# A change to a kernel

A Trainium2 kernel in raw Bass. Each change is traced through the code before it is run; then its result is given, and at the end why.

## The inputs

From the reference program:

~~~python
D_MODEL = 1024
BATCH = 1
SEQ = 256
DEPTH = 2
CHUNK = 64
N_BRANCH = 4
W_BRANCH = 512
LRU_HEADS = 8
LRU_BLOCK = W_BRANCH // LRU_HEADS
LRU_CONV = 4
LRU_C = 8.0
SWA_HEADS = 8
SWA_KV_HEADS = 2
SWA_HEAD_DIM = W_BRANCH // SWA_HEADS
SWA_WINDOW = 128
SWA_PREV_CHUNKS = SWA_WINDOW // CHUNK - 1
ROPE_THETA = 10000.0
MLSTM_HEADS = 4
MLSTM_HEAD_DIM = W_BRANCH // MLSTM_HEADS
CONV_WIDTH = 31
D_FF = 2816
FFN_RESIDUAL = 0.5
PLE_DIM = 256
N_NORMS = 4
LN_EPS = 1e-5
DEEPNORM_ALPHA = (2 * DEPTH) ** 0.25
DEEPNORM_BETA = (8 * DEPTH) ** -0.25
MASK_VALUE = -1e30
_COLS = (W_BRANCH, W_BRANCH,
         SWA_HEADS * SWA_HEAD_DIM, SWA_KV_HEADS * SWA_HEAD_DIM, SWA_KV_HEADS * SWA_HEAD_DIM,
         W_BRANCH, W_BRANCH, W_BRANCH, W_BRANCH, MLSTM_HEADS, MLSTM_HEADS,
         W_BRANCH, W_BRANCH,
         N_BRANCH * D_MODEL)
SPLIT_POINTS = tuple(int(c) for c in np.cumsum(_COLS)[:-1])
N_IN = int(sum(_COLS))
MLSTM_F_COL = SPLIT_POINTS[9]
~~~

The reference program's inputs, by name, type and shape:

~~~text
x: float32 [1, 256, 1024]
p: float32 [2, 1, 256, 256]
ln_g: float32 [2, 4, 1024]
ln_b: float32 [2, 4, 1024]
ffn_w_in: float32 [2, 2, 1024, 5632]
ffn_w_out: float32 [2, 2, 2816, 1024]
w_in: float32 [2, 1024, 8968]
b_in: float32 [2, 8968]
conv_w: float32 [2, 4, 512]
conv_b: float32 [2, 512]
w_rg: float32 [2, 2, 8, 64, 64]
b_rg: float32 [2, 2, 512]
lru_lambda: float32 [2, 512]
sinks: float32 [2, 8]
dw_w: float32 [2, 31, 512]
dw_b: float32 [2, 512]
cln_g: float32 [2, 512]
cln_b: float32 [2, 512]
w_br: float32 [2, 4, 512, 1024]
w_out: float32 [2, 1024, 1024]
ple_w: float32 [2, 256, 1024]
ple_gate_w: float32 [2, 1024, 1024]
ple_gate_b: float32 [2, 1024]
~~~

## The kernel

This version passes the check below. Parts that the changes do not touch are left out, as marked.

~~~python
from contextlib import ExitStack
import numpy as np
import concourse.bass as bass
from concourse import mybir
F32 = mybir.dt.float32
F32R = mybir.dt.float32r
ALU = mybir.AluOpType
ACT = mybir.ActivationFunctionType
AX_X = mybir.AxisListType.X
P = 128
DEPTH = 2
T = 256
TT = T // P
# ... lines 14 to 17 left out
W = 512
KW = W // P
NB = 4
L = 64
NCH = T // L
# ... lines 23 to 26 left out
ALPHA = float((2 * DEPTH) ** 0.25)
# ... lines 28 to 49 left out
AT_PW = AT_FFN2 + FFN_CHUNKS
AT_PG = AT_PW + 1
CHUNKS = AT_PG + 4
# ... lines 53 to 62 left out
K_ID, K_TRI, K_COS, K_SIN, K_SEL, K_ONE = 0, 128, 256, 512, 768, 896
K_N = K_ONE + 256
# ... lines 65 to 74 left out
def constants():
# ... lines 76 to 83 left out
    for h in range(HEADS_C):
        c[32 * h + h, K_SEL:K_SEL + P] = 1.0
    c[:, K_ONE:] = 1.0
    return c
def build(nc, x, p, ln_g, ln_b, ffn_w_in, ffn_w_out, w_in, b_in, conv_w, conv_b, w_rg, b_rg,
# ... lines 89 to 91 left out
    with ctx:
        def sb(name, shape, dt=F32):
            return ctx.enter_context(nc.sbuf_tensor(name, shape, dt))
        def sem(name):
            return ctx.enter_context(nc.semaphore(name))
        raw = sb("raw", [P, RAWS, SLOT])
        whi = sb("whi", [P, RING, SLOT], F32R)
        wlo = sb("wlo", [P, RING, SLOT], F32R)
        xtok = sb("xtok", [P, TT, D])
        big = sb("big", [P, 2176])
        r = big[:, 0:TT * D].rearrange("p (t d) -> p t d", t=TT)
        gv = sb("gv", [P, D + 8])
        g_bc = gv[:, 0:D]
        b_bc = sb("b_bc", [P, D])
        wide = sb("wide", [P, 2080])
        xT = wide[:, 0:KD * T].rearrange("p (k t) -> p k t", k=KD)
        xhl = sb("xhl", [P, 2, KD, T], F32R)
        xhi, xlo = xhl[:, 0], xhl[:, 1]
        bh = sb("bh", [P, 2 * KW * T], F32R)
        bhi = bh[:, 0:2 * KW * T].rearrange("p (s m t) -> p s m t", s=2, m=KW)
        blo = sb("blo", [P, 2, KW, T], F32R)
        hhi = [bhi[:, 1, 0:2, :], bhi[:, 1, 2:4, :], bhi[:, 0, 2:4, :]]
        hlo = [blo[:, 1, 0:2, :], blo[:, 1, 2:4, :], blo[:, 0, 2:4, :]]
        S = sb("S", [P, 8, 1024])
        kc = sb("kc", [P, K_N])
        pc = sb("pc", [P, DEPTH, PCN])
        w_gates = sb("w_gates", [P, KW, P])
        u_other = sb("u_other", [P, KW, T])
# ... lines 120 to 125 stand in the diff
        sk = sb("sk", [P, 16])
        ifc = sb("ifc", [P, 16])
        row_sets = sb("row_sets", [P, 3, T])
        rows, ifr, ceilings = row_sets[0:4], row_sets[0:16, 0, :], row_sets[:, 1, :]
        rstd = sb("rstd", [P, TT])
        stats = sb("stats", [P, TT, 2, 6])
        mv = sb("mv", [P, TT, 2])
        lam4 = sb("lam4", [P, DEPTH, KW])
        spt = sb("spt", [P, 6, 2 * KW])
        acol = sb("acol", [P, 4, 4])
        emm = sb("emm", [P, 2, 4])
        den = sb("den", [P, 3, 8])
        soft = sb("soft", [P, 5, 16])
        half = sb("half", [P, 1])
        ones_d = sb("ones_d", [P, P])
        gl = big[:, 0:KW * (T + TAPS - 1)].rearrange("p (m t) -> p m t", m=KW)
        yc = big[:, 1144:1144 + 1024].rearrange("p (m t) -> p m t", m=KW)
        axp = wide[:, 0:KW * (T + LTAPS - 1)].rearrange("p (m t) -> p m t", m=KW)
# ... lines 144 to 149 stand in the diff
        E1 = b_bc[:, 0:512].rearrange("p (h t) -> p h t", h=4)
        scT = S[:, 4:6, :].rearrange("p a b -> p (a b)")[:, 0:1536].rearrange("p (h t) -> p h t", h=4)
        qraw = S[:, 6:8, :].rearrange("p a b -> p (a b)")[:, 0:1280].rearrange("p (m t) -> p m t", m=5)
        qrot = S[:, 4:6, :].rearrange("p a b -> p (a b)")[:, 0:1280].rearrange("p (m t) -> p m t", m=5)
        qr = S[:, 2, :].rearrange("p (g c h q) -> p g c h q", g=2, c=NCH, h=2)
        kr = S[:, 3, 0:PAD + T]
# ... lines 156 to 162 stand in the diff
        usum = S[:, 1, 512:1024].rearrange("p (q t) -> p q t", q=2)
        hf = S[:, 1, 0:512].rearrange("p (q t) -> p q t", q=2)
        ps = ctx.enter_context(nc.psum_tensor("ps", [P, 8, 512], F32))
        ident = kc[:, K_ID:K_ID + P]
        def heads_read(a, u):
            return a.rearrange("p (k u m d) -> p u k m d", u=2, m=4, d=64)[:, u]
        def heads_paired(a, u):
            return a.rearrange("p (k m u d) -> p u k m d", u=2, m=4, d=64)[:, u]
        raw_full = [sem(f"raw_full{i}") for i in range(RAWS)]
        a_made = sem("a_made")
        down_done = sem("down_done")
        mix_done = sem("mix_done")
        ifc_made = sem("ifc_made")
        if_T = sem("if_T")
        act_step = sem("act_step")
        ax_made = sem("ax_made")
        bA_made = sem("bA_made")
        bC_made = sem("bC_made")
        bD_made = sem("bD_made")
        bhi_made = sem("bhi_made")
        bk_made = sem("bk_made")
        blo_made = sem("blo_made")
        bq_made = sem("bq_made")
        chunk_used = sem("chunk_used")
        ck_made = sem("ck_made")
        co_made = sem("co_made")
        consts_in = sem("consts_in")
# ... lines 190 to 240 left out
        pb_in = sem("pb_in")
        pg_done = sem("pg_done")
# ... lines 243 to 257 left out
        rows_in = [sem(f"rows_in{l}") for l in range(DEPTH)]
        rows_made = sem("rows_made")
        rstd_made = sem("rstd_made")
        s_done = sem("s_done")
        sc_made = sem("sc_made")
        sgd_made = sem("sgd_made")
        sig_made = sem("sig_made")
        silu_made = sem("silu_made")
        u_made = sem("u_made")
        var_made = sem("var_made")
        vec_step = sem("vec_step")
        vw_made = sem("vw_made")
        whi_made = sem("whi_made")
        wlo_made = sem("wlo_made")
        whi_half = sem("whi_half")
        wif_cast = sem("wif_cast")
        wif_made = sem("wif_made")
        h0_T = sem("h0_T")
        gsum_made = sem("gsum_made")
        x_in = [sem(f"x_in{t}") for t in range(TT)]
        head_in = [sem(f"head_in{i}") for i in range(4)]
        head_hi = sem("head_hi")
        head_lo = sem("head_lo")
        ones_made = sem("ones_made")
        xhat_T = sem("xhat_T")
# ... lines 283 to 288 stand in the diff
        plo = blo[:, 0, 0:2, :]
        block = ctx.enter_context(nc.Block())
        @block.sync
        def _(sp):
            def chunk(c, src, shape, by_rows=False):
                slot = c % RAWS
                if c < 2:
                    dst = raw[:, slot, :].rearrange("p (k u n) -> p k u n", k=4, u=2)
                    for h in range(2):
                        for u in range(2):
                            sp.dma_start(dst[:, 2 * h:2 * h + 2, u], src[:, 2 * h:2 * h + 2, u]).then_inc(head_in[2 * c + h], 16)
                    return
                if c >= RAWS:
                    sp.wait_ge(wlo_made, c - RAWS + 1)
                n = int(np.prod(shape))
                dst = raw[:, slot, 0:n]
                if len(shape) == 2:
                    dst = dst.rearrange("p (k n) -> p k n", k=shape[0])
                elif len(shape) == 3:
                    dst = dst.rearrange("p (k u n) -> p k u n", k=shape[0], u=shape[1])
                for u in range(2):
                    if by_rows:
                        sp.dma_start(dst[64 * u:64 * u + 64], src[u]).then_inc(raw_full[slot], 16)
                        continue
                    a = (slice(None), slice(None), u) if len(shape) == 3 else \
                        (slice(None), slice(u * shape[0] // 2, (u + 1) * shape[0] // 2))
# ... lines 315 to 329 left out
            sp.dma_start(kc[:, K_ID:K_ID + P], consts[:, K_ID:K_ID + P]).then_inc(ident_in, 16)
            sp.dma_start(xtok[:, 0, :], x[0, 0:P, :]).then_inc(x_in[0], 16)
            for l in range(DEPTH):
                base = l * CHUNKS
                ffn(base + AT_FFN1, l, 0)
                for g, off in enumerate(GROUPS):
# ... lines 336 to 339 left out
                    for kk in range(2):
                        chunk(c + kk, tiles(w_in[l], 4 * kk, 4, off, W), (4, W))
                for s in range(8):
                    n, hf_ = ORDER[s // 2], s % 2
                    for kk in range(2):
                        chunk(base + gate_chunk(s, kk), tiles(w_in[l], 4 * kk, 4, GATES + n * D + hf_ * W, W), (4, W))
                    if s == 6:
                        continue
                    for e in (6, 7) if s == 7 else (s,):
                        n, hf_ = ORDER[e // 2], e % 2
                        c = base + branch_chunk(e)
                        if n == 1:
                            heads = w_br[l, n].rearrange("(u m p) n -> u p m n", u=2, p=64)
                            chunk(c, [heads[u, :, :, hf_ * W:hf_ * W + W] for u in range(2)], (4, W), by_rows=True)
                        else:
                            chunk(c, tiles(w_br[l, n], 0, 4, hf_ * W, W), (4, W))
                c = base + AT_OUT
                for kk in range(2):
                    for cg in range(2):
                        chunk(c, tiles(w_out[l], 4 * kk, 4, cg * W, W), (4, W))
# ... lines 360 to 362 left out
                c = base + AT_PG
                for cg in range(2):
                    for kk in range(2):
                        chunk(c, tiles(ple_gate_w[l], 4 * kk, 4, cg * W, W), (4, W))
                        c += 1
            sp.wait_ge(xtok_made, 16 * DEPTH - 2)
            sp.dma_start(out[0, 0:P, :], xtok[:, 0, :]).then_inc(out_done, 16)
            for h in range(2):
                sp.wait_ge(xtok_made, 16 * DEPTH - 1 + h)
                sp.dma_start(out[0, P:T, W * h:W * h + W], xtok[:, 1, W * h:W * h + W]).then_inc(out_done, 16)
            sp.wait_ge(out_done, 48)
        @block.gpsimd
        def _(pool):
# ... lines 376 to 383 left out
            def load_layer(l):
# ... lines 385 to 392 left out
                pool.dma_start(cvb[:, :], b_in[l:l + 1, C_V:C_V + W].to_broadcast([P, W])).then_inc(lay_in, 16)
                pool.dma_start(snk[:, :], sinks[l:l + 1, :].to_broadcast([P, 8])).then_inc(lay_in, 16)
            nc.gpsimd.memset(ones_d[:, :], 1.0 / W).then_inc(ones_made, 1)
            nc.gpsimd.memset(half[:, :], -0.5)
            pool.wait_ge(wlo_made, 10)
            for l in range(DEPTH):
# ... lines 399 to 417 left out
            pool.dma_start(kc[:, K_ID + P:], consts[:, K_ID + P:]).then_inc(consts_in, 16)
            load_gb(0, 0)
            load_layer(0)
            for l in range(DEPTH):
                for i in range(4):
                    nn = 4 * l + i
                    for t in range(TT):
# ... lines 425 to 428 left out
                    if i == 1:
                        pool.dma_start(S[:, 3, 0:512].rearrange("p (t d) -> p t d", t=TT),
                                       p[l, 0].rearrange("(t p) d -> p t d", p=P)).then_inc(p_in, 16)
                        pool.dma_start(S[:, 4, :], ple_gate_b[l:l + 1, :].to_broadcast([P, D])).then_inc(pb_in, 16)
                    if nn < 4 * DEPTH - 1:
                        pool.wait_ge(xtok_made, 4 * (nn + 1))
                        if i == 0:
                            pool.wait_ge(u_made, l + 1)
                            for a in (0, 64):
                                pool.dma_start(u_other[a:a + 64, :, :], s4(1)[64 - a:128 - a, :, :]).then_inc(other_in, 16)
# ... lines 439 to 447 left out
                    if i == 1:
                        if l + 1 < DEPTH:
                            load_layer(l + 1)
        @block.scalar
        def _(act):
# ... lines 453 to 458 left out
            def hi(c, paired=False):
                slot, source = c % RING, c % RAWS
                act.wait_ge(raw_full[source], 32 * ((c + 1) // RAWS))
                if c >= RING:
                    act.wait_ge(chunk_used, c - RING + 1)
                if paired:
                    for u in range(2):
                        nc.scalar.copy(heads_paired(whi[:, slot, :], u), heads_read(raw[:, source, :], u)).then_inc(whi_half, 1)
                else:
                    for u in range(2):
                        half_ = slice(SLOT // 2 * u, SLOT // 2 * (u + 1))
                        nc.scalar.copy(whi[:, slot, half_], raw[:, source, half_]).then_inc(whi_half, 1)
            def his(upto):
                while made[0] < min(upto, DEPTH * CHUNKS):
                    hi(made[0], paired=made[0] % CHUNKS in AT_BQ)
                    made[0] += 1
            def ffn(c0, n0, middle=None):
                for j in range(NFF):
# ... lines 477 to 486 left out
                    if j == 0:
                        act.wait_ge(chunk_used, g + 2)
# ... lines 489 to 492 left out
                    if j == 0:
# ... lines 494 to 497 left out
                        nc.scalar.copy(hhi[0], ps[:, 7, :].rearrange("p (q t) -> p q t", q=2)).then_inc(hhi_made, 1)
                        his(g + RING + 2)
                    else:
                        act.wait_ge(h_made, 2 * n + 2)
                        nc.scalar.copy(hhi[j % HIDS], hf).then_inc(hhi_made, 1)
                        his(g + RING + 2)
            def split_x(n, t):
                for g in range(2):
                    act.wait_ge(xhat_T, 4 * n + 2 * t + g + 1)
                    half_x = ps[:, 2 + 2 * t + g, :].rearrange("p (k t) -> p k t", k=4)
                    nc.scalar.copy(xhi[:, 4 * g:4 * g + 4, P * t:P * t + P], half_x).then_inc(xhi_made, 1)
            def evac(l, dst, func, col, bank, signal, tiles=KW):
                for m in range(tiles):
                    ins = nc.scalar.activation(dst[:, m, :], ps[:, bank + m // 2, 256 * (m % 2):256 * (m % 2) + 256],
                                               func, bias=pc[:, l, col + m:col + m + 1])
                ins.then_inc(signal, 1)
            def flat(bank, n):
                return ps[:, bank:bank + n, :].rearrange("p a b -> p (a b)")
            def head(i):
                act.wait_ge(head_in[i], 32)
                nc.scalar.copy(whi[:, i // 2, 1024 * (i % 2):1024 * (i % 2) + 1024],
# ... lines 519 to 525 left out
            for l in range(DEPTH):
# ... lines 527 to 529 left out
                nc.scalar.copy(wifs[:, :, 0:8], wif[:, :, :]).then_inc(wif_cast, 1)
# ... lines 531 to 534 left out
                if l == 0:
                    act.wait_ge(pc_made, DEPTH)
# ... lines 537 to 539 left out
                def group(g):
                    his(base + AT_IN + 2 * g + RING + 1)
                    act.wait_ge(chunk_used, base + AT_IN + 2 * g + 2)
# ... lines 543 to 545 left out
                nc.scalar.copy(ifr[:, :], ps[0:16, 6, 0:256]).then_inc(ifr_made, 1)
                group(1)
                evac(l, sg, ACT.Sigmoid, bias_col(D_G), 2, sgd_made)
# ... lines 549 to 558 left out
                for h in range(1, 4):
                    nc.scalar.copy(ceilings[32 * h:32 * h + 4, :], ceilings[0:4, :]).then_inc(rows_spread, 1)
# ... lines 561 to 563 left out
                evac(l, s4(3), ACT.Sigmoid, PC_RG, 4, gates_made)
                evac(l, s4(4), ACT.Sigmoid, PC_RG + 4, 6, gates_made)
# ... lines 566 to 581 left out
                nc.scalar.copy(bhi[:, 0, :, :], s4(5)).then_inc(bhi_made, 1)
                group(7)
                evac(l, s4(3), ACT.Sigmoid, bias_col(C_O), 2, co_made)
# ... lines 585 to 587 left out
                act.wait_ge(chunk_used, base + AT_STEP)
# ... lines 589 to 593 left out
                for s in range(8):
                    n = ORDER[s // 2]
                    if s == 4:
                        act.wait_ge(pv_done, l + 1)
                        nc.scalar.copy(bhi[:, 0, :, :].rearrange("p m t -> p (m t)"), flat(4, 2)).then_inc(bhi_made, 1)
# ... lines 599 to 603 left out
                    if s == 6:
# ... lines 605 to 615 left out
                        nc.scalar.copy(bhi[:, 1, :, :], s4(1)).then_inc(bhi_made, 1)
                    act.wait_ge(chunk_used, base + gate_chunk(s, 1) + 1)
# ... lines 618 to 620 left out
                    elif s < 7:
                        act.wait_ge(prod_made, 8 * l + s)
                    if s < 7:
                        evac(l, sg, ACT.Sigmoid, bias_col(GATES + n * D + (s % 2) * W), 0, sig_made)
                    else:
                        evac(l, s4(4), ACT.Sigmoid, bias_col(GATES + n * D + (s % 2) * W), 4, sig_made)
                    if s == 0:
                        act.wait_ge(bC_made, l + 1)
                        nc.scalar.copy(bhi[:, 1, :, :], s4(3)).then_inc(bhi_made, 1)
                    if s == 3:
                        act.wait_ge(p_T, l + 1)
                        for pr in range(2):
                            ins = nc.scalar.copy(S[:, 4 + pr, :], flat(4 + 2 * pr, 2))
                        ins.then_inc(pt_made, 1)
                for h in range(2):
                    act.wait_ge(prod_made, 8 * l + 7 + h)
                    nc.scalar.copy(xhi[:, 4 * h:4 * h + 4, :], merged[:, 4 * h:4 * h + 4, :]).then_inc(mhi_made, 1)
                    his(base + AT_OUT + 3 + h)
                his(base + AT_FFN2 + 2)
                split_x(4 * l + 2, 0)
                his(base + AT_FFN2 + 4)
                split_x(4 * l + 2, 1)
# ... lines 643 to 648 stand in the diff
                his(base + CHUNKS)
                split_x(4 * l + 3, 1)
                for a, (t, c) in enumerate(BY_TOKENS):
                    if a == 2:
# ... lines 653 to 661 stand in the diff
        @block.vector
        def _(dve):
            made = [0]
            step = [0]
            def link(ins):
                step[0] += 1
                ins.then_inc(vec_step, 1)
                dve.wait_ge(vec_step, step[0])
            def lo(c, paired=False):
                slot, source = c % RING, c % RAWS
                for u in range(2):
                    dve.wait_ge(whi_half, 2 * (c - 2) + u + 1)
                    if paired:
                        low, source_, high = [f(a, u) for f, a in ((heads_paired, wlo[:, slot, :]), (heads_read, raw[:, source, :]),
                                                                   (heads_paired, whi[:, slot, :]))]
                    else:
                        half_ = slice(SLOT // 2 * u, SLOT // 2 * (u + 1))
                        low, source_, high = wlo[:, slot, half_], raw[:, source, half_], whi[:, slot, half_]
                    ins = nc.vector.tensor_tensor(low, source_, high.bitcast(F32), ALU.subtract)
                ins.then_inc(wlo_made, 1)
            def los(upto):
                while made[0] < min(upto, DEPTH * CHUNKS):
                    lo(made[0], paired=made[0] % CHUNKS in AT_BQ)
                    made[0] += 1
            def ffn(c0, n0, middle=None):
# ... lines 687 to 692 left out
                def sums(n, q, g):
                    if q == 0:
                        dve.wait_ge(gate0_done, n + 1)
                    else:
                        dve.wait_ge(chunk_used, g + 2)
# ... lines 698 to 706 left out
                for j in range(NFF):
# ... lines 708 to 722 left out
                    nc.vector.tensor_tensor(hlo[j % HIDS], src, hhi[j % HIDS].bitcast(F32),
                                            ALU.subtract).then_inc(hlo_made, 1)
                    los(g + RING + 2)
            def low_x(n, t):
                for g in range(2):
                    dve.wait_ge(xhi_made, 4 * n + 2 * t + g + 1)
                    cols = slice(P * t, P * t + P)
                    nc.vector.tensor_tensor(xlo[:, 4 * g:4 * g + 4, cols],
                                            ps[:, 2 + 2 * t + g, :].rearrange("p (k t) -> p k t", k=4),
                                            xhi[:, 4 * g:4 * g + 4, cols].bitcast(F32), ALU.subtract).then_inc(xlo_made, 1)
            def half_of(a, t, c):
                return a[:, t, W * c:W * c + W]
            def norm(l, i, quarters, following, middle=None):
                nn = 4 * l + i
                last = nn == 4 * DEPTH - 1
                if nn == 0:
                    for t in range(TT):
# ... lines 740 to 742 left out
                def normalise(t):
                    dve.wait_ge(gb_in, 32 * (nn + 1))
                    dve.wait_ge(var_made, 2 * nn + t + 1)
                    for c in range(2):
                        ins = nc.vector.scalar_tensor_tensor(half_of(r, t, c), half_of(r, t, c), mv[:, t, 0:1],
                                                             g_bc[:, W * c:W * c + W], ALU.subtract, ALU.mult)
                        link(ins)
                    dve.wait_ge(rstd_made, 2 * nn + t + 1)
                    for c in range(2):
                        nc.vector.scalar_tensor_tensor(half_of(xtok, t, c), half_of(r, t, c), rstd[:, t:t + 1],
                                                       b_bc[:, W * c:W * c + W], ALU.mult,
                                                       ALU.add).then_inc(xtok_made, 1)
                for a, (t, c, make) in enumerate(quarters):
                    make()
                    ins = nc.vector.bn_stats(stats[:, t, c, :], half_of(r, t, c))
                    if c == 1:
# ... lines 759 to 761 left out
                        if last or (i == 3 and t == 0):
# ... lines 763 to 769 left out
            def ffn_quarters(n, last_chunk):
                def make(a, t, c):
                    if a < 3:
                        dve.wait_ge(down_done, 3 * n + a + 1)
                    else:
                        dve.wait_ge(chunk_used, last_chunk + 1)
# ... lines 776 to 802 left out
            def channel_sum(a, signal):
                pairs = big[:, 0:512].rearrange("p (m t) -> p m t", m=2)
                link(nc.vector.tensor_tensor(pairs, a[:, 0:2, :], a[:, 2:4, :], ALU.add))
                nc.vector.tensor_tensor(csum, pairs[:, 0, :], pairs[:, 1, :], ALU.add).then_inc(signal, 1)
            def branch_low(slot, src, count):
                dve.wait_ge(bhi_made, count)
                nc.vector.tensor_tensor(blo[:, slot, :, :], src, bhi[:, slot, :, :].bitcast(F32),
                                        ALU.subtract).then_inc(blo_made, 1)
            def merged_low(l, h):
                dve.wait_ge(mhi_made, 2 * l + h + 1)
                nc.vector.tensor_tensor(xlo[:, 4 * h:4 * h + 4, :], merged[:, 4 * h:4 * h + 4, :],
                                        xhi[:, 4 * h:4 * h + 4, :].bitcast(F32),
                                        ALU.subtract).then_inc(mlo_made, 1)
            def parameters():
                for l in range(DEPTH):
# ... lines 818 to 821 left out
            def decay_arguments():
                dve.wait_ge(pc_made, DEPTH)
                for l in range(DEPTH):
# ... lines 825 to 828 left out
                    if l + 1 < DEPTH:
# ... lines 830 to 839 left out
            def head_low(i):
# ... lines 841 to 844 left out
                part = slice(1024 * (i % 2), 1024 * (i % 2) + 1024)
                nc.vector.tensor_tensor(wlo[:, i // 2, part], raw[:, i // 2, part], whi[:, i // 2, part].bitcast(F32),
                                        ALU.subtract).then_inc(wlo_made if i % 2 else head_lo, 1)
# ... lines 848 to 853 left out
            for l in range(DEPTH):
# ... lines 855 to 859 left out
                nc.vector.tensor_tensor(wifs[:, :, 8:16], wif[:, :, :], wifs[:, :, 0:8].bitcast(F32),
                                        ALU.subtract).then_inc(wif_made, 1)
# ... lines 862 to 864 left out
                def group(g):
                    los(base + AT_IN + 2 * g + RING + 1)
                    dve.wait_ge(chunk_used, base + AT_IN + 2 * g + 2)
                group(0)
                for t in range(TT):
# ... lines 870 to 883 left out
                ifc2 = ifc[:, :].rearrange("p (t x) -> p t x", t=TT)
                fcol = ifc2[:, :, 4:8]
                f8 = [fg[:, k, :].rearrange("p (t h) -> p t h", t=TT) for k in (0, 4)]
                both = ps[:, 6, 256:288].rearrange("p (t h x) -> p t h x", t=TT, h=2)
                link(nc.vector.tensor_tensor(ifc2, both[:, :, 0], bif[:, :].unsqueeze(1).to_broadcast([P, TT, 8]), ALU.add))
# ... lines 889 to 906 left out
                link(nc.vector.tensor_tensor_scan(cum, kc[0:4, K_ONE:K_ONE + T], ps[0:4, 7, 256:512], 0.0, ALU.mult, ALU.add))
                link(nc.vector.tensor_tensor(rows[:, 0, :], ps[0:4, 7, 0:256], cum, ALU.subtract))
# ... lines 909 to 935 left out
                for h in range(4):
                    mt = ps[:, 4 + h, 256:512]
                    nc.vector.tensor_scalar(E0[:, h, :], mt, acol[:, 0, h:h + 1], 0.0, ALU.subtract, ALU.max)
                    ins = nc.vector.tensor_scalar(E1[:, h, :], mt[:, P:T], acol[:, 1, h:h + 1], 0.0,
                                                  ALU.subtract, ALU.max)
# ... lines 941 to 960 left out
                tri = kc[:, K_TRI:K_TRI + P].unsqueeze(1).to_broadcast([P, 4, P])
# ... lines 962 to 981 left out
                for s in range(8):
                    if s == 1:
                        branch_low(1, s4(3), NB * l + 2)
                        dve.wait_ge(v_turned, l + 1)
                        nc.vector.tensor_copy(vw[:, :, :].rearrange("p c e -> p (c e)"), ps[:, 7, :]).then_inc(vw_made, 1)
                        dve.wait_ge(rot_in, 64 * (l + 1))
                        cos = kc[:, K_COS:K_COS + T].unsqueeze(1)
                        sin = kc[:, K_SIN:K_SIN + T].unsqueeze(1)
# ... lines 990 to 993 left out
                        for g in range(2):
                            a, b = (q[:, 2 * g:2 * g + 2, :].rearrange("p h (c q) -> p c h q", c=NCH) for q in (qraw, qrot))
# ... lines 996 to 999 left out
                    if s == 6:
                        dve.wait_ge(mean_done, l + 1)
                        nc.vector.tensor_tensor(yc, yc, ps[:, 6, 0:256].unsqueeze(1).to_broadcast([P, KW, T]),
                                                ALU.subtract).then_inc(d_made, 1)
# ... lines 1004 to 1027 left out
                    if s == 1:
# ... lines 1029 to 1033 left out
                        for hp in range(2):
                            for u in range(2):
                                a = slice(64 * hp, 64 * hp + 64)
# ... lines 1037 to 1044 left out
                        nc.vector.tensor_tensor(soft[:, 2, :], sk[:, :], soft[:, 1, :], ALU.subtract)
                        nc.vector.tensor_tensor(pf, sf, soft[:, 1, :].unsqueeze(2).to_broadcast([P, 16, P]),
                                                ALU.subtract).then_inc(p_arg, 1)
# ... lines 1048 to 1057 left out
                    for e in (6, 7) if s == 7 else (s,):
                        dve.wait_ge(chunk_used, base + branch_chunk(e) + 1)
# ... lines 1060 to 1063 left out
                        gate = S[:, 4, :] if e == 7 else S[:, 0, :]
                        if e < 2:
                            nc.vector.tensor_tensor(half_m, br, gate, ALU.mult).then_inc(prod_made, 1)
                        else:
                            dve.wait_ge(prod_made, 8 * l + e)
                            link(nc.vector.tensor_tensor(S[:, 3, :], br, gate, ALU.mult))
                            nc.vector.tensor_tensor(half_m, half_m, S[:, 3, :], ALU.add).then_inc(prod_made, 1)
                        if e == 6:
                            merged_low(l, 0)
                            los(base + AT_OUT + 2)
                        if e == 4:
                            conv_taps(l, 8)
                los(base + AT_OUT + 3)
                merged_low(l, 1)
                los(base + AT_FFN2 + 1)
                def mixed(a, t, c):
                    if t == 0:
                        dve.wait_ge(mix_done, 2 * l + c + 1)
                    else:
                        dve.wait_ge(chunk_used, base + AT_FFN2 - 1 + c)
                    residual(t, c, ps[:, 4 + 2 * t + c, :])
                norm(l, 1, [(t, c, lambda a=a, t=t, c=c: mixed(a, t, c)) for a, (t, c) in enumerate(BY_TOKENS)],
                     base + AT_FFN2)
                def embed():
                    pT = S[:, 3, 512:1024]
                    dve.wait_ge(p_turned, l + 1)
                    nc.vector.tensor_copy(pT, ps[:, 6, :]).then_inc(pT_made, 1)
# ... lines 1091 to 1096 stand in the diff
                dve.wait_ge(pb_in, 16 * (l + 1))
                def gate(a):
                    t, c = BY_TOKENS[a]
                    if t == 0:
                        dve.wait_ge(pg_done, 2 * l + c + 1)
                    else:
                        dve.wait_ge(chunk_used, base + AT_PG + 2 * c + 2)
                    nc.vector.tensor_tensor(S[:, 5 + t, W * c:W * c + W], ps[:, 2 + 2 * t + c, :],
                                            S[:, 4, W * c:W * c + W], ALU.add).then_inc(z_made, 1)
# ... lines 1106 to 1112 stand in the diff
                        low_x(4 * l + 4, 0)
                    e = S[:, 5 + t, W * c:W * c + W]
                    dve.wait_ge(zs_made, 4 * l + a + 1)
                    link(nc.vector.tensor_tensor(e, e, ps[:, 6 * t + c, :], ALU.mult))
                    residual(t, c, e)
                norm(l, 3, [(t, c, lambda a=a, t=t, c=c: embedded(a, t, c)) for a, (t, c) in enumerate(BY_TOKENS)],
                     base + CHUNKS)
        @block.tensor
        def _(pe):
            xh, xl = xhi, xlo
            def mm3(dst, a_hi, a_lo, b_hi, b_lo, start, stop):
                nc.tensor.matmul(dst, a_hi, b_hi, start=start, stop=False, skip_group_check=True)
                nc.tensor.matmul(dst, a_hi, b_lo, start=False, stop=False, skip_group_check=True)
                return nc.tensor.matmul(dst, a_lo, b_hi, start=False, stop=stop, skip_group_check=True)
            def weights(c, k, n):
                slot = c % RING
                return [w[:, slot, 0:k * n].rearrange("p (k n) -> p k n", k=k) for w in (whi, wlo)]
            def chunk_ready(c, j=0):
                pe.wait_ge(wlo_made, c + 1 + RING * j)
            def fresh_tokens(c0, t, bank, n, signal=None, between=None):
                for kk in range(2):
                    chunk_ready(c0 + kk)
                    pe.wait_ge(xhi_made, 4 * n + 2 * t + kk + 1)
                    by_whi, by_wlo, by_xlo = token_products(c0, t, bank, kk)
# ... lines 1137 to 1142 left out
                    for k in range(4):
                        ins = by_xlo(k, last=kk == 1 and k == 3)
                    if t == 1:
                        ins.then_inc(chunk_used, 1)
                if signal is not None:
                    ins.then_inc(signal, 1)
            def token_products(c0, t, bank, kk):
                x = slice(P * t, P * t + P)
                w, v = weights(c0 + kk, 4, W)
                def one(a, b, k, first=False, last=False):
                    return nc.tensor.matmul(ps[:, bank, :], a[:, 4 * kk + k, x], b[:, k, :], start=first, stop=last,
                                            skip_group_check=True)
                return (lambda k: one(xh, w, k, first=kk == 0 and k == 0), lambda k, last=False: one(xh, v, k, last=last),
                        lambda k, last=False: one(xl, w, k, last=last))
            def first_tokens(signal, between):
                for kk in range(2):
# ... lines 1159 to 1174 left out
                        pe.wait_ge(xlo_made, 2)
                        by_xlo(0)
                        by_xlo(1)
                        pe.wait_ge(head_lo, 2)
                        by_wlo(0)
                        by_wlo(1)
                        pe.wait_ge(whi_made, 2)
                        by_whi(2)
                        by_whi(3)
                        by_xlo(2)
                        by_xlo(3)
                        between()
                    chunk_ready(kk)
                    by_wlo(2)
                    ins = by_wlo(3, last=kk == 1)
                ins.then_inc(signal, 1)
            def cm_chunk(c, kk, bank, bh, bl, first=True, last=True):
                chunk_ready(c)
                w, v = weights(c, 4, W)
                for m in range(KW):
                    for k in range(4):
                        ins = mm3(ps[:, bank + m // 2, 256 * (m % 2):256 * (m % 2) + 256],
# ... lines 1197 to 1209 stand in the diff
                    ins.then_inc(signal, 1)
            def turn_half(n, t, g):
                if n > 0:
                    pe.wait_ge(xtok_made, 4 * (n - 1) + 2 * t + 1 + g)
                for k in range(4):
                    ins = nc.tensor.transpose(ps[:, 2 + 2 * t + g, P * k:P * k + P],
                                              xtok[:, t, 512 * g + P * k:512 * g + P * k + P], ident)
                ins.then_inc(xhat_T, 1)
            def turn_x(n, t):
                for g in range(2):
                    turn_half(n, t, g)
            def ffn(c0, n0, version, middle=None, late=None):
                def turn_hidden():
                    pe.wait_ge(h_made, 2 * n0 + 2)
                    for q in range(2):
                        for t in range(TT):
                            ins = nc.tensor.transpose(ps[:, 7, 256 * q + P * t:256 * q + P * t + P],
                                                      hf[:, t, P * q:P * q + P], ident)
                    ins.then_inc(h0_T, 1)
                def gate_up(j):
                    n, c = n0 + j, c0 + gu_at(j)
                    for kk in range(2):
                        chunk_ready(c + kk)
                        w, v = [a[:, (c + kk) % RING, :].rearrange("p (k u n) -> p k u n", k=4, u=2) for a in (whi, wlo)]
                        for q in (1, 0) if j == 1 and kk == 0 else (0, 1):
# ... lines 1235 to 1238 left out
                            for u in range(2):
                                for k in range(4):
                                    nc.tensor.matmul(ps[:, 2 * q + u, :], w[:, k, u, P * q:P * q + P], xhl[:, :, 4 * kk + k, :],
                                                     start=kk == 0 and k == 0, stop=False, skip_group_check=True)
                                    ins = nc.tensor.matmul(ps[:, 2 * q + u, 256:512], v[:, k, u, P * q:P * q + P],
                                                           xh[:, 4 * kk + k, :], start=False, stop=kk == 1 and k == 3,
                                                           skip_group_check=True)
                            if kk == 1 and q == 0:
                                ins.then_inc(gate0_done, 1)
                        ins.then_inc(chunk_used, 1)
                        if j == 1 and kk == 0:
                            turn_hidden()
                def down(j, t):
# ... lines 1252 to 1256 left out
                    for cg in range(2):
                        for k in range(2):
                            ins = mm3(ps[:, 4 + 2 * t + cg, :], hi[:, k, P * t:P * t + P], lo[:, k, P * t:P * t + P],
                                      w[:, k, W * cg:W * cg + W], v[:, k, W * cg:W * cg + W],
                                      start=j == 0 and k == 0, stop=j == NFF - 1 and k == 1)
                        if t == 1 and cg == 1:
                            ins.then_inc(chunk_used, 1)
# ... lines 1264 to 1274 left out
                else:
                    fresh_tokens(c0, 0, 0, version, signal=gate0_done, between=first_half if early else None)
# ... lines 1277 to 1285 left out
                for t in range(TT):
                    down(0, t)
                for j in range(2, NFF - 2):
                    gate_up(j)
                    for t in range(TT):
# ... lines 1291 to 1300 left out
                if late is not None:
                    pe.wait_ge(pc_made, DEPTH)
                turn_x(version + 1, 0)
                down(NFF - 1, 1)
            def parameters():
                for l in range(DEPTH):
# ... lines 1307 to 1313 left out
            def keep_busy(count):
                for _ in range(count):
                    nc.tensor.matmul(ps[:, 7, 0:P], ones_d[:, :], ones_d[:, :], start=True, stop=True, skip_group_check=True)
# ... lines 1317 to 1322 left out
            for l in range(DEPTH):
# ... lines 1324 to 1328 left out
                def group(g, between=None):
                    off = GROUPS[g]
                    bank = 2 * (g % 2)
                    if out_by[g] is not None:
                        pe.wait_ge(*out_by[g])
                    if off == "kv":
# ... lines 1335 to 1337 left out
                        for m in range(2):
                            for k in range(KD):
                                ins = mm3(ps[:, bank, 256 * m:256 * m + 256], w[:, k, P * m:P * m + P],
                                          v[:, k, P * m:P * m + P], xh[:, k, :], xl[:, k, :],
                                          start=m == 0 and k == 0, stop=k == KD - 1)
                        ins.then_inc(chunk_used, 1)
                        return
                    for kk in range(2):
                        if kk == 1 and between is not None:
                            between()
                        cm_chunk(base + AT_IN + 2 * g + kk, kk, bank, xh, xl, first=kk == 0, last=kk == 1)
                def mm(dst, a, b, start=True, stop=True):
                    return nc.tensor.matmul(dst, a, b, start=start, stop=stop, skip_group_check=True)
# ... lines 1351 to 1355 left out
                for k in range(KD):
                    mm(ps[0:16, 6, 0:256], wifs[:, k, :], xh[:, k, :], start=k == 0, stop=False)
                    ins = mm(ps[0:16, 6, 0:256], wifs[:, k, :], xl[:, k, :], start=False, stop=k == KD - 1)
# ... lines 1359 to 1361 left out
                for t in range(TT):
# ... lines 1363 to 1367 left out
                for g in range(2):
                    for t in range(TT):
# ... lines 1370 to 1374 left out
                def gate_blocks():
                    pe.wait_ge(u_made, l + 1)
                    pe.wait_ge(other_in, 32 * (l + 1))
                    for m in range(KW):
                        cols = slice(256 * (m % 2), 256 * (m % 2) + 256)
                        for g, inputs in enumerate((s4(1), u_other)):
# ... lines 1381 to 1386 left out
                pe.wait_ge(consts_in, 16)
# ... lines 1388 to 1390 left out
                for t in range(TT):
# ... lines 1392 to 1394 left out
                for h in range(4):
                    if h == 3:
                        pe.wait_ge(cols_T, l + 1)
                    ins = mm(ps[:, 4 + h, 256:512], kc[32 * h:32 * h + 4, K_SEL:K_SEL + P], ceilings[32 * h:32 * h + 4, :])
# ... lines 1399 to 1410 left out
                for t in range(TT):
# ... lines 1412 to 1418 left out
                def product(s, bank):
                    pe.wait_ge(blo_made, NB * l + s // 2 + 1)
                    slot = STEP_SLOT[s // 2]
                    cm_chunk(base + branch_chunk(s), 0, bank, bhi[:, slot, :, :], blo[:, slot, :, :])
                for s in range(8):
# ... lines 1424 to 1427 left out
                    for kk in range(2):
# ... lines 1429 to 1431 left out
                        cm_chunk(base + gate_chunk(s, kk), kk, 4 if s == 7 else 0, xh, xl, first=kk == 0, last=kk == 1)
                    if s == 0:
                        pe.wait_ge(hc_made, l + 1)
                        for h in range(4):
                            for t in range(TT):
# ... lines 1437 to 1440 left out
                    if s == 1:
# ... lines 1442 to 1444 left out
                        for ch in range(NCH):
# ... lines 1446 to 1474 left out
                    if s == 0:
                        for ch in range(NCH):
                            ins = nc.tensor.transpose(ps[:, 7, P * ch:P * ch + P], vT[:, L * ch:L * ch + P], ident)
                        ins.then_inc(v_turned, 1)
                    if s == 3:
                        pe.wait_ge(pt_made, l + 1)
                        for ch in range(NCH):
                            for kv in range(2):
                                for par in range(2):
                                    dst = ps[64 * par:64 * par + 64, 4 + kv, :].rearrange("p (a t) -> p a t", a=2)
                                    ins = mm(dst[:, :, L * ch:L * ch + L], vw[:, ch, 64 * par:64 * par + 64],
# ... lines 1486 to 1488 left out
                def out(kk, cg, t):
                    tokens(base + AT_OUT + 2 * kk + cg, kk, 4, cg, t, mix_done if kk == 1 and t == 0 else None, last=t == 1)
# ... lines 1491 to 1500 left out
                out(1, 1, 1)
                def embedding_input():
                    pe.wait_ge(p_in, 16 * (l + 1))
                    for k in range(2):
                        for t in range(TT):
                            ins = nc.tensor.transpose(ps[:, 6, 256 * k + P * t:256 * k + P * t + P],
                                                      S[:, 3, 256 * t + P * k:256 * t + P * k + P], ident)
                    ins.then_inc(p_turned, 1)
                ffn(base + AT_FFN2, (2 * l + 1) * NFF, nn + 2, middle=embedding_input)
                def embedding(t):
                    w, v = weights(base + AT_PW, 2, D)
                    for cg in range(2):
                        for k in range(2):
                            ins = mm3(ps[:, 6 * t + cg, :], phi[:, k, P * t:P * t + P], plo[:, k, P * t:P * t + P],
                                      w[:, k, W * cg:W * cg + W], v[:, k, W * cg:W * cg + W], start=k == 0, stop=k == 1)
                    return ins
                chunk_ready(base + AT_PW)
                pe.wait_ge(plo_made, l + 1)
                pe.wait_ge(h_made, 2 * (2 * l + 2) * NFF)
                embedding(0)
                pe.wait_ge(var_made, 2 * (nn + 3))
                embedding(1).then_inc(chunk_used, 1)
# ... lines 1523 to 1529 stand in the diff
                gate(1, 0, 0)
                gate(1, 1, 0)
                gate(0, 0, 1)
                gate(0, 1, 1)
                gate(1, 0, 1)
                if l + 1 < DEPTH:
                    turn_x(nn + 4, 0)
                gate(1, 1, 1)
_INS = ["x", "p", "ln_g", "ln_b", "ffn_w_in", "ffn_w_out", "w_in", "b_in", "conv_w", "conv_b", "w_rg",
        "b_rg", "lru_lambda", "sinks", "dw_w", "dw_b", "cln_g", "cln_b", "w_br", "w_out", "ple_w",
        "ple_gate_w", "ple_gate_b"]
def kernel(**inputs):
    import concourse.bacc as bacc
    from concourse.bass_utils import run_bass_kernel_spmd
    nc = bacc.Bacc("TRN2", target_bir_lowering=False, num_devices=1)
    arrays = {f"in_{n}": np.ascontiguousarray(inputs[n]) for n in _INS}
    arrays["in_consts"] = constants()
    args = [nc.dram_tensor(n, a.shape, mybir.dt.from_np(a.dtype), kind="ExternalInput").ap()
            for n, a in arrays.items()]
    out = nc.dram_tensor("out_x", (1, T, D), F32, kind="ExternalOutput").ap()
    build(nc, *args, out)
    got = run_bass_kernel_spmd(nc, [arrays], core_ids=[0])
    return got.results[0]["out_x"]
~~~

## The check

Each version is built for the chip and then run in the instruction-level simulator with its race detector on. The run must end, and the outputs must be finite and agree with the reference within bounds. A version can fail by a data race, a semaphore race, a deadlock, NaN or inf, wrong values, a read of memory that it has not written, or a refusal by the build. The simulator fills memory that was never written with NaN and refuses most reads of bytes that still belong to an earlier tile.

## Change 1, to the kernel above

~~~diff
--- before.py
+++ after.py
@@ -120,6 +120,7 @@
         wif = sb("wif", [P, KD, 8])
         wifs = sb("wifs", [P, KD, 16], F32R)
         bif = sb("bif", [P, 8])
+        bias_pair = sb("bias_pair", [P, W], F32R)
         fg = sb("fg", [P, 5, 8])
         cvb = sb("cvb", [P, W])
         snk = sb("snk", [P, 8])
@@ -144,6 +145,9 @@
         vext = gv[:, :].rearrange("p (s h e) -> p s h e", s=2, h=4)
         merged = xT
         csum = big[:, 512:768]
+        one_row = wifs.rearrange("p k n -> p (k n)")
+        def summed_by_pe(l, a):
+            return a == TT * 2 - 1 or (a > 0 and l + 1 < DEPTH)
         def s4(i):
             return S[:, i, :].rearrange("p (m t) -> p m t", m=KW)
         E0 = S[:, 1, :].rearrange("p (h t) -> p h t", h=4)
@@ -156,7 +160,7 @@
         vT = S[:, 7, 512:512 + PAD + T]
         Pm = S[:, 6:8, :].rearrange("p a (h j) -> p a h j", h=8)
         PT = S[:, 4:6, :].rearrange("p a (h j) -> p a h j", h=8)
-        vw = sb("vw", [P, NCH, P])
+        vw = u_other[:, 0:2, :].rearrange("p m (c e) -> p (m c) e", c=2)
         sg = s4(0)
         sil = S[:, 0, 0:512].rearrange("p (q t) -> p q t", q=2)
         gsum = S[:, 0, 512:1024].rearrange("p (q t) -> p q t", q=2)
@@ -283,6 +287,8 @@
         xhi_made = sem("xhi_made")
         xlo_made = sem("xlo_made")
         xtok_made = sem("xtok_made")
+        bias_hi = sem("bias_hi")
+        bias_made = sem("bias_made")
         z_made = sem("z_made")
         zs_made = sem("zs_made")
         phi = bhi[:, 0, 0:2, :]
@@ -643,6 +649,11 @@
                 def embed():
                     act.wait_ge(pT_made, l + 1)
                     nc.scalar.copy(phi, S[:, 3, 512:1024].rearrange("p (k t) -> p k t", k=2)).then_inc(phi_made, 1)
+                    act.wait_ge(pb_in, 16 * (l + 1))
+                    for c in range(2):
+                        nc.scalar.copy(bias_pair[64 * c:64 * c + 64], S[64 * c:64 * c + 64, 4, W * c:W * c + W]).then_inc(bias_hi, 1)
+                    act.wait_ge(consts_in, 16)
+                    nc.scalar.copy(one_row, kc[:, K_SEL:K_SEL + P]).then_inc(bias_made, 1)
                 ffn(base + AT_FFN2, (2 * l + 1) * NFF, embed)
                 his(base + AT_PW + 2)
                 split_x(4 * l + 3, 0)
@@ -653,9 +664,16 @@
                         his(base + CHUNKS + 2)
                     if a == 3 and l + 1 < DEPTH:
                         split_x(4 * l + 4, 0)
-                    act.wait_ge(z_made, 4 * l + a + 1)
                     z = S[:, 5 + t, W * c:W * c + W]
-                    nc.scalar.activation(z, z, ACT.Sigmoid).then_inc(zs_made, 1)
+                    if summed_by_pe(l, a):
+                        if t == 0:
+                            act.wait_ge(pg_done, 2 * l + c + 1)
+                        else:
+                            act.wait_ge(chunk_used, base + AT_PG + 2 * c + 2)
+                        nc.scalar.activation(z, ps[:, 2 + 2 * t + c, :], ACT.Sigmoid).then_inc(zs_made, 1)
+                    else:
+                        act.wait_ge(z_made, l + a + 1)
+                        nc.scalar.activation(z, z, ACT.Sigmoid).then_inc(zs_made, 1)
                 if l + 1 < DEPTH:
                     his(base + CHUNKS + 4)
                     split_x(4 * l + 4, 1)
@@ -1091,6 +1109,11 @@
                     dve.wait_ge(phi_made, l + 1)
                     nc.vector.tensor_tensor(plo, pT.rearrange("p (k t) -> p k t", k=2), phi.bitcast(F32),
                                             ALU.subtract).then_inc(plo_made, 1)
+                    dve.wait_ge(bias_hi, 2 * l + 2)
+                    for c in range(2):
+                        rows_ = slice(64 * c + 32, 64 * c + 64)
+                        nc.vector.tensor_tensor(bias_pair[rows_], S[rows_, 4, W * c:W * c + W], bias_pair[rows_].bitcast(F32),
+                                                ALU.subtract).then_inc(bias_made, 1)
                 ffn(base + AT_FFN2, (2 * l + 1) * NFF, embed)
                 norm(l, 2, ffn_quarters(2 * l + 1, base + AT_PW - 1), base + AT_PW)
                 los(base + CHUNKS)
@@ -1106,7 +1129,8 @@
                 def embedded(a, t, c):
                     if a == 2:
                         los(base + CHUNKS + 1)
-                    gate(a)
+                    if not summed_by_pe(l, a):
+                        gate(a)
                     if l + 1 < DEPTH and a == 2:
                         los(base + CHUNKS + 2)
                     if l + 1 < DEPTH and a == 3:
@@ -1197,13 +1221,13 @@
                                   w[:, k, P * m:P * m + P], v[:, k, P * m:P * m + P], bh[:, 4 * kk + k, :], bl[:, 4 * kk + k, :],
                                   start=first and k == 0 and m % 2 == 0, stop=last and k == 3)
                 ins.then_inc(chunk_used, 1)
-            def tokens(c, kk, bank, cg, t, signal=None, last=False):
+            def tokens(c, kk, bank, cg, t, signal=None, last=False, begun=False):
                 chunk_ready(c)
                 w, v = weights(c, 4, W)
                 for k in range(4):
                     ins = mm3(ps[:, bank + 2 * t + cg, :], xh[:, 4 * kk + k, P * t:P * t + P],
                               xl[:, 4 * kk + k, P * t:P * t + P], w[:, k, :], v[:, k, :],
-                              start=kk == 0 and k == 0, stop=kk == 1 and k == 3)
+                              start=kk == 0 and k == 0 and not begun, stop=kk == 1 and k == 3)
                 if last:
                     ins.then_inc(chunk_used, 1)
                 elif signal is not None:
@@ -1523,7 +1547,13 @@
                 def gate(cg, kk, t):
                     if cg == 0:
                         pe.wait_ge(xlo_made, 4 * (nn + 3) + 2 * t + kk + 1)
-                    tokens(base + AT_PG + 2 * cg + kk, kk, 2, cg, t, pg_done if kk == 1 and t == 0 else None, last=t == 1)
+                    by_pe = summed_by_pe(l, 2 * t + cg)
+                    if kk == 0 and by_pe:
+                        pe.wait_ge(bias_made, 3 * l + 3)
+                        nc.tensor.matmul(ps[:, 2 + 2 * t + cg, :], one_row[64 * cg:64 * cg + 64], bias_pair[64 * cg:64 * cg + 64],
+                                         start=True, stop=False, skip_group_check=True)
+                    tokens(base + AT_PG + 2 * cg + kk, kk, 2, cg, t, pg_done if kk == 1 and t == 0 else None, last=t == 1,
+                           begun=by_pe)
                 gate(0, 0, 0)
                 turn_x(nn + 3, 1)
                 gate(0, 1, 0)
~~~

### Trace

1. The hunks in order.
   - New `bias_pair` [128, 512] F32R.
   - `one_row` is a flat view of `wifs`; `summed_by_pe` is a predicate.
   - `vw` becomes a view of `u_other[:, 0:2, :]`.
   - Semaphores `bias_hi` and `bias_made`.
   - ACT `embed` fills `bias_pair` and `one_row`.
   - The ACT sigmoid loop reads PSUM banks 3, 4, 5 for the summed quarters and changes its `z_made` count.
   - DVE `embed` writes the low rows of `bias_pair`; DVE `embedded` skips `gate(a)` for those quarters.
   - PE `tokens` gains `begun`; PE `gate` adds one matmul of `one_row` by `bias_pair`.

2. Space and shapes. The old `vw` was [128, 4, 128] fp32, 2048 bytes per partition. `bias_pair` is 512 four-byte words, also 2048, so SBUF does not grow. `u_other` is [128, 4, 256]; the first two m give 512 words, and "p m (c e) -> p (m c) e" with c=2 gives [128, 4, 128], contiguous. `one_row` is 8 × 16 = 128 columns, matching `kc[:, K_SEL:K_SEL + P]`. The call `wifs.rearrange` is made on the tensor rather than on a slice; nothing printed shows that form failing.

3. Does `vw` collide with `u_other`? The pool DMA fills `u_other`, and `gate_blocks` on PE waits `other_in` 32(l+1) before reading it. The DVE copy into `vw` waits `v_turned`, which PE raises at s=0. The definition of `gate_blocks` precedes the s loop, but its call is in left-out lines; `gates_made` evacuations on ACT precede the s loop, which places its results before it. The Trainium skill's TensorE page says matmuls start and complete in program order, so `v_turned` follows those reads. In layer 1 the DMA waits `xtok_made` and `u_made` 2, long after `pv_done` of layer 0. Closed.

4. What does the bias matmul compute? `constants` sets rows 32h+h: 0, 33, 66, 99. For cg=0 the operand rows are 0..63, selecting 0 and 33. ACT copies rounded bias into rows 0..63; DVE then replaces `slice(32, 64)` by bias minus high. Row 0 is high, row 33 is low. For cg=1, rows 64..127 select 66 (high) and 99 (low, from `slice(96, 128)`), with columns `W * c`. The sum is the bias in all 128 output rows. The initialisation of the other constant rows is left out; the existing ceilings product already depends on zeros near each selected row.

5. Operand legality. The F32R values are written by ACT copies and by a DVE subtraction into an F32R tile, as for `phi` and `plo`. The DVE inputs and output all start at partition 32 or 96, the same quadrant. K=64 at start 0 or 64 with N=512 fills one bank. The following K=128 matmul needs those same rows, so it is not a concurrent separate row tile. No objection.

6. Who writes `bias_pair` and `one_row` first? ACT waits `pb_in` 16(l+1) before reading `S[:, 4]`, and `consts_in` 16 before reading `kc`. DVE waits `bias_hi` 2l+2: 2, then 4. `bias_made` gets two from DVE and one from ACT per layer: 3, then 6. PE waits 3l+3: 3, then 6, the full total each time. Could layer 1 increments satisfy a layer 0 wait? ACT's layer 1 writes come after its a=3 wait `chunk_used >= base + AT_PG + 4`, past every bias matmul. They cannot.

7. Is `wifs` still in use when `one_row` is written? The gate-column matmuls read it at the layer's start; ACT later waits many `chunk_used` values, for example in `group`. The layer 1 `wif_cast` copy follows ACT's layer 0 a=3 wait, so PE's reads of `one_row` are complete. DVE's half is written after reading the cast. Ordered both ways.

8. PSUM start. With `begun`, the first token matmul has start False, and the bias matmul has start True over the whole 2 KiB bank, with M=128 covering four quadrants. The PSUM page says such a first matmul clears bits and overwrites, and later ones add. a=0 keeps the old start, as do a=1 and a=2 in layer 1. Is the bank free, given that the bias matmul precedes `chunk_ready`? For a=1, bank 3 was last read by `low_x` g=1; `gate(0,1,0)` already waited `xlo_made` 4(nn+3)+2. For a=2, the cg=0 wait on +3 stands before the bias matmul. For a=3, `gate(0,1,1)` waited +4. Free in all three.

9. Counts in the sigmoid loop. Layer 0: DVE raises `z_made` only for a=0, to 1; ACT waits 0+0+1. Layer 1: a=0,1,2 raise it to 2, 3, 4; ACT waits 2, 3, 4. Summed a=1 waits `pg_done` 2; a=2 waits `chunk_used` base+AT_PG+2, raised by `gate(0,1,1)`; a=3 waits +4, raised by `gate(1,1,1)`. `zs_made` still rises four times a layer.

10. What went with the skipped DVE `gate`? Its `pg_done` and `chunk_used` waits. DVE next reads banks `6 * t + c`, written by `embedding`; `zs_made` carries ACT's wait on later PE work, so order remains. Does `low_x(4l+4, 0)` now overwrite `xlo` while t=0 gates read it? It waits `xhi_made`, which follows `split_x` on `xhat_T` from `turn_x(nn+4, 0)`, queued on PE after `gate(1,0,1)` and hence after every t=0 gate. Early `los` calls still wait `whi_half`, which follows the slot's `chunk_used`. Closed.

11. Reuse of the banks ACT now reads. `turn_x(nn+4, 0)` overwrites banks 2 and 3 after `xtok_made` for t=0, which needs `zs_made` a=0 and a=1. Banks 4 and 5 are next written after t=1 `xtok_made`, likewise behind a=2 and a=3.

12. Is there a cycle? In layer 0 at a=3, ACT runs `split_x`, needing PE's `turn_x`, needing DVE's t=0 normalise, needing only a=0 and a=1. PE then reaches `gate(1,1,1)` and frees ACT's last wait. At a=2 ACT's `his` precedes the sigmoid, unchanged, so DVE's `los` can proceed. In `embed`, ACT does not wait on DVE's new work. The p and bias DMAs are issued together, so `pb_in` arrives.

13. The riskiest new access is ACT's PSUM read of bank 3 against the following transposes; it closes by `zs_made` feeding `xtok_made`. The reuse of `wifs` closes by `chunk_used` base+AT_PG+4. What remains uncertain is the `rearrange` on a bare tensor and the left-out lines. The forecast is a pass.

Verdict before the run: it passes the check (chance of passing: 86 in 100).

### Result

The version passed the check. It also gave the right result on a Trainium2 chip.

## Why change 1 passed

A near version failed with a data race:

~~~text
RaceCondition: Single-core race (core 0)
WRITE(S) without proper synchronization with prior op WRITE(S) which is Activation instruction #428, but this WRITE is only synchronized with Activation instructions through #427.
Prior Instruction I-1732 : ACT Activation wait:S[z_made]>=0 out=[dt.float32@S_set+5120:[[8192, 128], [1, 512]]] in=[dt.float32@S_set+5120:[[8192, 128], [1, 512]], 0, 1, 0] func=ActivationFunctionType.Sigmoid  update:S[zs_made]++1
[cut]
~~~

From that version to this one:

~~~diff
--- before.py
+++ after.py
@@ -149,6 +149,4 @@
         def summed_by_pe(l, a):
             return a == TT * 2 - 1 or (a > 0 and l + 1 < DEPTH)
-        def z_count(l, a):
-            return l + (0 if a == 0 else 1) if l + 1 < DEPTH else l + min(a + 1, 3)
         def s4(i):
             return S[:, i, :].rearrange("p (m t) -> p m t", m=KW)
@@ -675,5 +673,5 @@
                         nc.scalar.activation(z, ps[:, 2 + 2 * t + c, :], ACT.Sigmoid).then_inc(zs_made, 1)
                     else:
-                        act.wait_ge(z_made, z_count(l, a))
+                        act.wait_ge(z_made, l + a + 1)
                         nc.scalar.activation(z, z, ACT.Sigmoid).then_inc(zs_made, 1)
                 if l + 1 < DEPTH:
~~~

The easiest place to break is the count that ACT waits for before the in-place sigmoid on `z`. `summed_by_pe` now makes DVE skip `gate(a)` for some quarters, so `z_made` no longer rises four times a layer. In layer 0 only a=0 raises it, to 1; in layer 1 a=0, 1, 2 raise it to 2, 3, 4.

`act.wait_ge(z_made, l + a + 1)` asks for exactly 1, then 2, 3, 4, so each sigmoid follows the DVE addition that fills its quarter.

The near version's `z_count(l, a)` gives `l + 0`, that is 0, for layer 0, a=0; in layer 1 it gives 2, 3, 4, the same as the present line. The message prints `wait:S[z_made]>=0` on the Sigmoid at `S_set+5120` with 512 columns, which is `S[:, 5, 0:512]`, the a=0 quarter. A wait for 0 holds back nothing, so ACT could read and write `z` around DVE's addition into the same bytes. The other write is cut from the message; it is likely that addition in `gate`, since the later multiplication waits `zs_made`.

The deciding rule comes from the code's counts; the message shows what a count one too low does. The run on the chip is a separate result and also came out right.

The trace in hindsight. Step 9 decided it: it recounts `z_made` as 1 in layer 0 and 2, 3, 4 in layer 1 against the waits, exactly where the near version broke. Step 13 instead names the bank 3 read as the riskiest access; that one is closed too, by `zs_made` feeding `xtok_made`.

Steps 3, 7 and 12 lean partly on left-out lines: the call of `gate_blocks`, the gate-column waits and where `normalise` is called. Step 4 left open the initial zeros of the other constant rows, and step 2 the `rearrange` on a bare tensor. The pass settles that this version builds, ends and gives right values with both; it does not show the unseen lines.

To carry over. When a change makes some loop trips stop raising a semaphore, recount its value after each remaining trip in every layer and compare it with each wait; a wait that comes out as 0 orders nothing.
